# A change to a kernel

A Trainium2 kernel in raw Bass. Each change is traced through the code before it is run; then its result is given, and at the end why.

## The inputs

From the reference program:

~~~python
D_MODEL = 2048
BATCH = 1
SEQ = 256
DEPTH = 1
DEC_BATCH = 8
DEC_SEQ = 1
PAST_LEN = 1024
PAGE_SIZE = 128
N_ATTN_HEADS = 16
HEAD_DIM = 64
ATTN_WIDTH = N_ATTN_HEADS * HEAD_DIM
MOBA_BLOCK = 256
MOBA_TOPK = 3
Q_SWEEP = 16
D_INNER = D_MODEL
SSM_HEADDIM = 64
N_SSM_HEADS = D_INNER // SSM_HEADDIM
N_SSM_GROUPS = 8
D_STATE = 128
CONV_WIDTH = 4
CONV_DIM = D_INNER + 2 * N_SSM_GROUPS * D_STATE
SSD_CHUNK = 128
D_FF = -(-8 * D_MODEL // (3 * 256)) * 256
EPS = 1e-6
IN_PROJ_DIM = 3 * ATTN_WIDTH + D_INNER + CONV_DIM + N_SSM_HEADS + 2 * D_MODEL
kernel_name = "moba_mamba2_gated_parallel_decoder_step"
_drawn_inputs = setup_inputs
def setup_inputs(seed: int = 0) -> dict:
    key = jax.random.key(seed)
    ks = jax.random.split(key, 28)
    f32 = jnp.float32
    n_pages = PAST_LEN // PAGE_SIZE
    n_used = DEC_BATCH * n_pages
    n_phys = n_used + (n_used + 3) // 4
    def nrm(k, shape, scale=1.0):
        return scale * jax.random.normal(k, shape, f32)
    def gain(k, n):
        return 1.0 + 0.05 * jax.random.normal(k, (DEPTH, n), f32)
    page_table = jax.random.permutation(ks[6], n_phys)[:n_used].reshape(DEC_BATCH, n_pages).astype(jnp.int32)
    dt0 = jnp.exp(jax.random.uniform(ks[11], (DEPTH, N_SSM_HEADS), f32, math.log(1e-3), math.log(1e-1)))
    dt_bias = dt0 + jnp.log(-jnp.expm1(-dt0))
    a_log = jnp.log(jax.random.uniform(ks[12], (DEPTH, N_SSM_HEADS), f32, 1.0, 16.0))
    return {
        "x_prompt": nrm(ks[0], (BATCH, SEQ, D_MODEL)),
        "x_sample": nrm(ks[1], (DEC_BATCH, DEC_SEQ, D_MODEL)),
        "cache_k": nrm(ks[2], (DEPTH, n_phys, PAGE_SIZE, N_ATTN_HEADS, HEAD_DIM)),
        "cache_v": nrm(ks[3], (DEPTH, n_phys, PAGE_SIZE, N_ATTN_HEADS, HEAD_DIM)),
        "state_conv": nrm(ks[4], (DEPTH, DEC_BATCH, CONV_WIDTH - 1, CONV_DIM)),
        "state_ssm": nrm(ks[5], (DEPTH, DEC_BATCH, N_SSM_HEADS, SSM_HEADDIM, D_STATE), 0.3),
        "page_table": page_table,
        "norm_mix_pre": gain(ks[7], D_MODEL),
        "w_in": nrm(ks[8], (DEPTH, D_MODEL, IN_PROJ_DIM), D_MODEL ** -0.5),
        "conv_w": nrm(ks[9], (DEPTH, CONV_WIDTH, CONV_DIM), CONV_WIDTH ** -0.5),
        "conv_b": nrm(ks[10], (DEPTH, CONV_DIM), 0.01),
        "dt_bias": dt_bias,
        "a_log": a_log,
        "d_skip": 1.0 + 0.05 * jax.random.normal(ks[13], (DEPTH, N_SSM_HEADS), f32),
        "ssm_norm": gain(ks[14], D_INNER),
        "w_attn_out": nrm(ks[15], (DEPTH, ATTN_WIDTH, D_MODEL), ATTN_WIDTH ** -0.5),
        "w_ssm_out": nrm(ks[16], (DEPTH, D_INNER, D_MODEL), D_INNER ** -0.5),
        "w_out": nrm(ks[17], (DEPTH, D_MODEL, D_MODEL), D_MODEL ** -0.5),
        "norm_mix_post": gain(ks[18], D_MODEL),
        "norm_ffn_pre": gain(ks[19], D_MODEL),
        "w_gate": nrm(ks[20], (DEPTH, D_MODEL, D_FF), D_MODEL ** -0.5),
        "w_up": nrm(ks[21], (DEPTH, D_MODEL, D_FF), D_MODEL ** -0.5),
        "w_down": nrm(ks[22], (DEPTH, D_FF, D_MODEL), D_FF ** -0.5),
        "norm_ffn_post": gain(ks[23], D_MODEL),
    }
def setup_inputs(seed=0):
    import zlib
    import numpy as np
    out = dict(_drawn_inputs(seed))
    spreads = {}
    factors = {'conv_b': 3.569}
    for name, (base, spread) in spreads.items():
        noise = np.random.default_rng([zlib.crc32(name.encode()), seed]).standard_normal(out[name].shape)
        drawn = base * np.exp(spread * noise) if base else spread * noise
        out[name] = __import__('jax').numpy.asarray(drawn.astype(out[name].dtype))
    for name, factor in factors.items():
        out[name] = (out[name] * factor).astype(out[name].dtype)
    return out
~~~

## The kernel

This version passes the check below. Parts that the changes do not touch are left out, as marked.

~~~python
import concourse.bass as bass
from concourse import mybir
from contextlib import ExitStack
fp32 = mybir.dt.float32
f32r = mybir.dt.float32r
i32 = mybir.dt.int32
ALU = mybir.AluOpType
ACT = mybir.ActivationFunctionType
AX = mybir.AxisListType
P = 128
D = 2048
KT = D // P
TP = 256
# ... lines 14 to 17 left out
AW = HEADS * HD
AT = AW // P
# ... lines 20 to 23 left out
CT = XT + 2 * NG
# ... lines 25 to 34 left out
COL_Q, COL_Z, COL_X, COL_DT, COL_GA, COL_GS = 0, 3072, 5120, 9216, 9248, 11296
KG = 8
RING = 4
LAG = 3
def bass_hybrid_decoder_layer(nc, a, o):
    ctx = ExitStack()
    with ctx:
# ... lines 42 to 64 left out
        conv_k = keep("conv_k", [P, 4, CT])
        conv_bias = keep("conv_bias", [P, CT])
# ... lines 67 to 81 left out
        K = 1024
        M0 = (room_end - arena - 16 * K) // 64 * 64
        attn = at("attn", [P, AT, T], fp32, M0)
        tails = at("tails", [P, CT, 3 + NB], fp32, M0 + AT * T * 4)
# ... lines 86 to 101 left out
        att_pt = at("att_pt", [P, 2, 3 * P], fp32, A2 + 11 * K)
# ... lines 103 to 105 left out
        conv_in = at("conv_in", [P, 2, 3 + TP + 4 * NB], fp32, A2 + 17 * K + 64)
        conv_out = at("conv_out", [P, 2, TP + 4 * NB], fp32, A2 + 19 * K + 512)
# ... lines 108 to 134 left out
        zs = at("zs", [P, XT, NB], fp32, M0 + AT * T * 4)
# ... lines 136 to 151 left out
        a_hi = at("a_hi", [P, AT, T], f32r, F0)
        a_lo = at("a_lo", [P, AT, T], f32r, F0 + AT * T * 4)
# ... lines 154 to 166 left out
        side = [ctx.enter_context(nc.psum_tensor(f"side{n}", [P, 512], fp32)) for n in range(4)]
# ... lines 168 to 172 left out
        class Phase:
            made = []
            def __init__(self, ws, col, kt, pairs, hi, lo, per=2):
# ... lines 176 to 178 left out
                self.lag = min(LAG, 2 * self.loads - 1)
# ... lines 180 to 182 left out
                self.iters = pairs // per
                assert pairs % per == 0 and (self.load0 % 2 == 0) and self.pair0 % 2 in (0, 1)
                assert self.iters == 1 or (per * self.loads % RING == 0 and per % 2 == 0)
# ... lines 186 to 188 left out
        ph_xbc = Phase([w_in], COL_X, KT, 16, x_hi, x_lo)
# ... lines 190 to 192 left out
        ph_ao = Phase([w_ao], 0, AT, 8, a_hi, a_lo, per=4)
# ... lines 194 to 198 left out
        free_out = [sem("free_out0"), sem("free_out1")]
        (hi_done, lo_done, mm_done, consts_in, pages_in, state_in, consts_made, x_in, x_tr, x_cp, nrm_sq, nrm_mm,
         nrm_sd, nrm_rs, h_mul, h_hi, h_lo, tok_tr, tok_out, cst_tr, cst_cp, qk_staged, v_staged, s_mm, s_masked,
         s_max, s_nmax, s_exp, s_rcp, s_norm, pt_mm, pt_cp, pv_mm, attn_cp, conv_st, conv_step, conv_tanh,
         xbc_done, tail_cp, dt_act, dt_dve, dt_tr, dt_tok, dt_sum, dt_ac, dt_de, xb_tr, r_mm, cb_mm, seg_done,
# ... lines 204 to 208 left out
         x1_in, ff_tanh, ff_hi, ff_lo, y2_done, y_tr, y_cp, y_out, cs_out, y_cp2, o_scaled, f_scaled, qb_in, pz_done, vm_done) = [sem(n) for n in (
            "hi_done lo_done mm_done consts_in pages_in state_in consts_made x_in x_tr x_cp nrm_sq nrm_mm "
            "nrm_sd nrm_rs h_mul h_hi h_lo tok_tr tok_out cst_tr cst_cp qk_staged v_staged s_mm s_masked "
            "s_max s_nmax s_exp s_rcp s_norm pt_mm pt_cp pv_mm attn_cp conv_st conv_step conv_tanh xbc_done "
# ... lines 213 to 225 left out
        def wait(eng, s, v):
            if not isinstance(v, int) or v > 0:
                eng.wait_ge(s, v)
        def then(eng, ins, s, v):
            ins.then_inc(s, 1)
            eng.wait_ge(s, v)
# ... lines 232 to 237 left out
        def blocks(eng, ph, step, evac=None, before=None, side_work=None):
            n = 2 * ph.loads
            def previous(i, j):
                par = (ph.pair0 + j - 1) % 2
                evac(ph.per * i + j - 1, par, (ph.pair0 + j - 1 - par) // 2 + ph.per // 2 * i)
            def body(i, first):
                for j in range(ph.per):
                    for q in range(n):
                        step(i, j, q, j * n + q)
                        if q == ph.lag - 1 and j == 0:
                            first()
                        elif q == ph.lag - 1 and evac:
                            previous(i, j)
                        if side_work:
                            side_work(i, j * n + q)
            body(0, before or (lambda: None))
            if ph.iters > 1:
                with eng.Fori(1, ph.iters) as i:
                    body(i, (lambda: previous(i, 0)) if evac else (lambda: None))
            end = ph.pairs - 1
            par = (ph.pair0 + end) % 2
            return (lambda: evac(end, par, (ph.pair0 + end - par) // 2)) if evac else None
        def none_free(ph):
            total = ph.pair0 + ph.pairs
            return [2 * ((total + 1) // 2), 2 * (total // 2)]
        CW = TP + 4 * NB
        def news(t, n):
            return t[:, n, TP + 3:TP + 3 + 4 * NB].rearrange("p (b w) -> p b w", w=4)
        def one(t, k):
            return t[:, bass.ds(k, 1)].rearrange("p o t -> p (o t)")
        def tok_dst(n):
            if n < 8:
                dst = (ktok, vtok)[n // 4][:, (n // 2) % 2, (n % 2) * 512:(n % 2) * 512 + 512]
                return dst, side[n % 4][:, :]
            return stok[:, (n - 8) * 512:(n - 7) * 512], side[n % 4][0:NB, :]
# ... lines 273 to 278 stand in the diff
        def y_dst(n):
            m, c = n // 3, n % 3
            rows = P if c < 2 else NB
            return ytok[0:rows, c, m * 512:(m + 1) * 512], side[n % 4][0:rows, :]
        block = ctx.enter_context(nc.Block())
        @block.sync
        def _(sp):
            def vec(ap):
                return ap.rearrange("(k p) -> p k", p=P)
            for c in range(2):
                sp.dma_start(xtok[:, c, :], a["x_prompt"][0, c * P:(c + 1) * P, :]).then_inc(x_in, 16)
            sp.dma_start(xtok[0:NB, 2, :], a["x_sample"][:, 0, :]).then_inc(x_in, 16)
            def load(ph, i, l):
                j, kg = l // ph.loads, l % ph.loads
                kts = min(KG, ph.kt - KG * kg)
                s = (ph.load0 + l) % RING
                w = ph.ws[j % len(ph.ws)]
                pair = (ph.per * i + j) if len(ph.ws) == 1 else i
                src = w[kg * KG * P:(kg * KG + kts) * P, bass.ds(ph.col + 256 * pair, 256)]
                wait(sp, lo_done, 2 * (ph.load0 + ph.per * ph.loads * i + l - RING) + 2)
                sp.dma_start(raw[:, s, 0:kts, :], src.rearrange("(k p) n -> p k n", p=P)).then_inc(loaded[s], 16)
            def weights(ph, side_work=None):
                def body(i):
                    for l in range(ph.per * ph.loads):
                        load(ph, i, l)
                        if side_work:
                            side_work(i, l)
                body(0)
                if ph.iters > 1:
                    with sp.Fori(1, ph.iters) as i:
                        body(i)
            with nc.allow_non_contiguous_dma(reason="per-channel vectors"):
                for n, g in enumerate(("norm_mix_pre", "norm_mix_post", "norm_ffn_pre", "norm_ffn_post", "ssm_norm")):
                    sp.dma_start(gains[:, n, :], vec(a[g][0])).then_inc(consts_in, 16)
                for n in range(4):
                    sp.dma_start(conv_k[:, n, :], vec(a["conv_w"][0, n])).then_inc(consts_in, 16)
                sp.dma_start(conv_bias[:, :], vec(a["conv_b"][0])).then_inc(consts_in, 16)
# ... lines 316 to 336 left out
            weights(ph_xbc)
# ... lines 338 to 356 left out
            def page_in(cache, b, g, freed, v):
                pg = sp.value_load(pages[0:1, bass.ds(NPG * b + g, 1)], min_val=0, max_val=a["cache_k"].shape[1] - 1)
                src = cache[bass.ds(pg, 1)].rearrange("g p n -> p g n")
                wait(sp, freed, v)
                sp.dma_start(kv[:, g % 4:g % 4 + 1, :], src).then_inc(kv_in[g % 4], 16)
            def k_in(b, g):
                if g == 0:
                    src = q_row[bass.ds(b, 1), :].rearrange("o n -> (o n)").partition_broadcast(P)
                    dst = qb[:, bass.ds(b % 2, 1), :].rearrange("p o n -> p (o n)")
                    if not (isinstance(b, int) and b == 0):
# ... lines 367 to 369 left out
            def k_side(ph):
                def side_work(i, l):
                    for m in (2 * l, 2 * l + 1):
                        at_ = earlier(i, m, SP_LAG, 8)
                        if at_:
                            k_in(*kpage(ph, *at_))
                        elif ph is ph_ga:
                            k_in(NB // 2 - 1, m + 8 - SP_LAG)
                return side_work
# ... lines 379 to 386 left out
            def state_rows(x, b, r):
                return x[bass.ds(b, 1), r * 512:(r + 1) * 512, :].rearrange("o (t p) n -> p (o t) n", p=P)
# ... lines 389 to 392 left out
            def state_load(i, m):
                b, r = 2 * i + m // 4, m % 4
                src = state_rows(hs, b, r)
                rows = bc_row[bass.ds(b, 1), :, r * 256:(r + 1) * 256].rearrange("o w n -> (o w) n")
# ... lines 397 to 415 left out
            for l in range(2):
                z_items(ph_z.iters, l, SP_LAG)
            for m in (6, 7):
                state_store(ph_z.iters - 1, m)
# ... lines 420 to 444 left out
        def _(gp):
            made = [0]
            def made_one(ins):
                made[0] += 1
                then(gp, ins, consts_made, made[0])
# ... lines 450 to 464 left out
            made_one(gp.memset(conv_in[:, :, 0:3], 0.0))
            gp.wait_ge(consts_in, 16 * 14)
            made_one(gp.tensor_scalar(out=conv_k[:, :, :], in0=conv_k[:, :, :], scalar1=0.5, scalar2=None,
                                      op0=ALU.mult))
            made_one(gp.tensor_scalar(out=conv_bias[:, :], in0=conv_bias[:, :], scalar1=0.5, scalar2=None,
                                      op0=ALU.mult))
# ... lines 471 to 478 left out
                                       base=-HEADS * b, pattern=[[-1, HEADS]], channel_multiplier=1)
                made_one(ins)
            assert made[0] == CONSTS
            for par in range(2):
                gp.wait_ge(free_out[par], none_free(ph_qkv)[par])
            gp.wait_ge(cst_cp, 8)
            def stage_qk(i):
                for w in range(2):
                    ins = gp.tensor_copy(qk_head[:, w:w + 1, :],
                                         qkv[:, bass.ds(i + AT * w, 1), 0:TP])
                ins.then_inc(qk_staged, 1)
            def stage_v(i):
                wait(gp, pv_mm, 2 * i)
                gp.tensor_copy(v_head[:, :, :], vtok[:, :, bass.ds(P * i, P)]).then_inc(v_staged, 1)
            def conv_pair(i, j):
# ... lines 494 to 500 stand in the diff
                    t = 4 * i + 2 * j + n
                    gp.wait_ge(free_out[(ph_xbc.pair0 + j) % 2], base + n + 1)
                    gp.tensor_copy(tails[:, bass.ds(t, 1), 0:3], conv_in[:, n:n + 1, TP:TP + 3])
                    gp.tensor_copy(tails[:, bass.ds(t, 1), 3:3 + NB],
                                   news(conv_in, n)[:, :, 3:4].rearrange("p b o -> p o b")).then_inc(tail_cp, 1)
            stage_qk(0)
# ... lines 507 to 514 stand in the diff
                conv_pair(i, 1)
            xbc_iter(0, True)
            with gp.Fori(1, ph_xbc.iters - 1) as i:
                xbc_iter(i, True)
            xbc_iter(ph_xbc.iters - 1, False)
            gp.wait_ge(dt_de, 2)
            gp.wait_ge(xb_cp[0], 8)
            gp.wait_ge(xb_cp[1], 4)
            def by_head(x):
                return x.rearrange("p (h d) -> p h d", d=HD)
            for g in range(NG):
                for c in range(2):
                    wait(gp, fin_mm, g)
                    w = dend[:, c, 4 * g:4 * g + 4].unsqueeze(2).to_broadcast([P, 4, HD])
                    then(gp, gp.tensor_tensor(out=by_head(xw1[:, c]), in0=by_head(xdt[:, c, g * 256:(g + 1) * 256]),
                                              in1=w, op=ALU.mult), xw_done, 2 * g + c + 1)
                w = cdec[:, 4 * g:4 * g + 4].unsqueeze(2).to_broadcast([P, 4, HD])
                gp.tensor_tensor(out=by_head(xw[:, :]), in0=by_head(xw1[:, 0]), in1=w, op=ALU.mult).then_inc(xwf_done, 1)
# ... lines 533 to 535 left out
            then(gp, gp.memset(expand[:, :], 1.0), ex_made, 1)
            then(gp, gp.affine_select(out=expand[:, :], in_=expand[:, :], compare_op=ALU.is_ge, fill=0.0, base=0,
                                      pattern=[[1, D]], channel_multiplier=-HD), ex_made, 2)
            then(gp, gp.affine_select(out=expand[:, :], in_=expand[:, :], compare_op=ALU.is_ge, fill=0.0,
                                      base=HD - 1, pattern=[[-1, D]], channel_multiplier=HD), ex_made, 3)
            def k_times_q(i):
                for n in range(2):
                    b = 2 * i + n
                    gp.wait_ge(qb_in, 16 * b + 16)
                    for g in range(NPG):
                        s = g % 4
                        gp.wait_ge(kv_in[s], 16 * (2 * b + g // 4 + 1))
                        gp.tensor_tensor(out=kv[:, s], in0=kv[:, s], in1=qb[:, n], op=ALU.mult).then_inc(k_mul, 1)
# ... lines 549 to 552 left out
            def place_p(b):
                cols = sc[:, 0:NPG, bass.ds(b, 1), :].rearrange("p g b h -> p g (b h)")
                if not isinstance(b, int):
                    gp.wait_ge(v_mm, NPG * b)
                    then(gp, gp.tensor_copy(pz[:, :, bass.ds(HEADS * b - HEADS, HEADS)],
                                            zero[:, :].unsqueeze(2).to_broadcast([P, NPG, HEADS])), pz_done, 2 * b + 1)
                gp.tensor_copy(pz[:, :, bass.ds(HEADS * b, HEADS)], cols).then_inc(pz_done, 1)
            then(gp, gp.memset(pz[:, :, :], 0.0), pz_done, 1)
# ... lines 561 to 564 left out
        def _(act):
            def func(out, in_, f=ACT.Copy, **kw):
                return nc.scalar.activation(out, in_, f, **kw)
            def hi_of(ph):
                def step(i, j, q, qq):
                    s, n, kts = (ph.load0 + qq // 2) % RING, qq % 2, k_tiles(ph, q)
                    if n == 0:
                        act.wait_ge(loaded[s], 16 * ((ph.load0 + qq // 2) // RING + 1 + ph.per * ph.loads // RING * i))
                    wait(act, mm_done, block_no(ph, i, qq) - RING + 1)
                    func(w_hi[:, (2 * ph.load0 + qq) % RING, 0:kts], raw[:, s, 0:kts, n * P:(n + 1) * P])\
                        .then_inc(hi_done, 1)
                return step
# ... lines 577 to 596 left out
            def qkv_evac(pr, par, gen):
                for n in range(2):
                    act.wait_ge(mm_done, last_block(ph_qkv, pr, n))
                    func(one(qkv, 2 * pr + n), gemm_ps[2 * par + n][:, 0:T]).then_inc(free_out[par], 1)
            def dt_evac(pr, par, gen):
                act.wait_ge(mm_done, last_block(ph_dt, pr, 1))
                func(dt_raw[:, :], gemm_ps[2 * par][0:SH, 0:T]).then_inc(free_out[par], 2)
            last = blocks(act, ph_qkv, hi_of(ph_qkv), qkv_evac)
            last = blocks(act, ph_dt, hi_of(ph_dt), dt_evac, last)
            last()
            for n in range(0, 14, 2):
                act.wait_ge(tok_tr, n + 1)
                func(*tok_dst(n)).then_inc(tok_cp[0], 1)
            def conv_evac(pr, par, gen):
                for n in range(2):
                    t = 2 * pr + n
                    act.wait_ge(mm_done, last_block(ph_xbc, pr, n))
                    act.wait_ge(conv_st, t + 1)
                    wait(act, tail_cp, t - 1)
# ... lines 616 to 648 stand in the diff
            then(act, func(dt_w[:, 2, :], dt_w[:, 1, :], ACT.Ln, bias=1.0), dt_act, 3)
            then(act, func(heads_c[:, 2:3], heads_c[:, 1:2], ACT.Exp), dt_act, 4)
            act.wait_ge(dt_dve, 3)
            func(dt_w[:, 3, 0:NB], dt_w[:, 4, TP:T]).then_inc(dt_act, 1)
            func(dt_w[:, 3, NB:2 * NB], dt_w[:, 5, TP:T], ACT.Exp).then_inc(dt_act, 1)
            act.wait_ge(dt_ac, 2)
            func(dend[:, :, :], dend[:, :, :], ACT.Exp).then_inc(dt_de, 1)
            func(cdec[:, :], side[1][:, 3 * SH:4 * SH], ACT.Exp).then_inc(dt_de, 1)
            for n in range(12):
                c, m = n // 6, n % 6
                if m >= 4:
                    act.wait_ge(xb_tr, n + 1)
                    func(btok[:, c, (m - 4) * 512:(m - 3) * 512], side[n % 4][:, :]).then_inc(xb_cp[1], 1)
            def fin_copy(g):
                act.wait_ge(fin_mm, g + 1)
                wait(act, fin_out, 16 * g)
# ... lines 665 to 692 left out
            def gate_evac(ph, gate):
                def evac(pr, par, gen):
                    for n in range(2):
                        act.wait_ge(mm_done, last_block(ph, pr, n))
                        func(one(gate, 2 * pr + n), gemm_ps[2 * par + n][:, 0:T], ACT.Tanh, scale=0.5)\
                            .then_inc(free_out[par], 1)
                return evac
            act.wait_ge(ct_out, 32)
            last = blocks(act, ph_gs, hi_of(ph_gs), gate_evac(ph_gs, gate_s))
            last = blocks(act, ph_ga, hi_of(ph_ga), gate_evac(ph_ga, gate_a), last)
            last()
            act.wait_ge(p_sub, 1)
            func(sc[:, :, :, :], sc[:, :, :, :], ACT.Exp, scale=SCALE).then_inc(p_exp, 1)
            def z_evac(pr, par, gen):
# ... lines 707 to 711 left out
            def state_act(i, m):
# ... lines 713 to 715 left out
                for t in range(4):
                    ins = func(stx[:, t, :], bc[:, s, 0, (t // 2) * P:(t // 2 + 1) * P],
                               scale=xdts[:, 4 * r + t, bass.ds(b, 1)])
                ins.then_inc(stx_done, 1)
            act.wait_ge(sx_mul, 1)
            blocks(act, ph_z, hi_of(ph_z), z_evac, None, state_act)()
            act.wait_ge(v_cp, 1)
            act.wait_ge(attn_cp, AT)
            for k in range(AT):
# ... lines 725 to 740 left out
            def so_evac(pr, par, gen):
# ... lines 742 to 745 left out
            def copy_evac(ph, dst):
                def evac(pr, par, gen):
                    for n in range(2):
                        act.wait_ge(mm_done, last_block(ph, pr, n))
                        func(one(dst, 2 * pr + n), gemm_ps[2 * par + n][:, 0:T]).then_inc(free_out[par], 1)
                return evac
            blocks(act, ph_ao, hi_of(ph_ao), None, None, norm_act)
            blocks(act, ph_so, hi_of(ph_so), so_evac)()
            blocks(act, ph_o, hi_of(ph_o), copy_evac(ph_o, mo))()
# ... lines 755 to 759 left out
            def ff_evac(pr, par, gen):
# ... lines 761 to 764 left out
                else:
                    for n in range(2):
                        act.wait_ge(free_out[par], 2 * gen + n + 1)
                        func(one(g_hi, pr - 1 + n), glu[:, 2, n, :]).then_inc(ff_hi, 1)
            blocks(act, ph_ff, hi_of(ph_ff), ff_evac)()
            blocks(act, ph_dn, hi_of(ph_dn), copy_evac(ph_dn, fo))()
# ... lines 771 to 775 left out
        def _(dve):
            v = nc.vector
            def mul(out, x, y):
                return v.tensor_tensor(out, x, y, ALU.mult)
            def stt(out, x, scalar, y, op0, op1):
                return v.scalar_tensor_tensor(out=out, in0=x, scalar=scalar, in1=y, op0=op0, op1=op1)
            def lo_of(ph):
                def step(i, j, q, qq):
                    s, n, kts = (ph.load0 + qq // 2) % RING, qq % 2, k_tiles(ph, q)
                    w = (2 * ph.load0 + qq) % RING
                    dve.wait_ge(hi_done, block_no(ph, i, qq) + 1)
                    v.tensor_tensor(w_lo[:, w, 0:kts], raw[:, s, 0:kts, n * P:(n + 1) * P],
                                    w_hi[:, w, 0:kts].bitcast(fp32), ALU.subtract).then_inc(lo_done, 1)
                return step
# ... lines 790 to 795 left out
            def scale_by_norm(dst, src, n, gain, done):
                dve.wait_ge(nrm_sd, n + 1)
                then(dve, v.reciprocal(stat_r[:, :], stat[:, :]), nrm_rs, n + 1)
                for k in range(KT):
                    ins = stt(dst[:, k, :], src[:, k, :], gains[:, gain, k:k + 1], stat_r[:, :], ALU.mult, ALU.mult)
                    ins.then_inc(*done)
            def x_lo_from(src, hi, lo, done, n, count):
                for k in range(count):
                    dve.wait_ge(done[0], n + k + 1)
                    v.tensor_tensor(lo[:, k, :], src[:, k, :], hi[:, k, :].bitcast(fp32), ALU.subtract)\
                        .then_inc(done[1], 1)
            dve.wait_ge(consts_made, CONSTS)
            squares(xT, 0, (x_cp, 0))
            scale_by_norm(xT, xT, 0, 0, (h_mul, 1))
            x_lo_from(xT, x_hi, x_lo, (h_hi, h_lo), 0, KT)
            blocks(dve, ph_qkv, lo_of(ph_qkv))
            blocks(dve, ph_dt, lo_of(ph_dt))
            for n in range(1, 14, 2):
# ... lines 814 to 828 stand in the diff
                    x = one(xbc, t)
# ... lines 830 to 838 stand in the diff
                         s_masked, 2 * i + x + 1)
                    for m, cols in enumerate((slice(0, P), slice(P, 3 * P))):
# ... lines 841 to 855 stand in the diff
            then(dve, v.tensor_tensor(dt_w[:, 4, :], dt_w[:, 3, :], dt_w[:, 2, :], ALU.add), dt_dve, 2)
            then(dve, v.tensor_scalar(dt_w[:, 5, :], dt_w[:, 4, :], heads_c[:, 2:3], -1.0, ALU.mult, ALU.mult),
                 dt_dve, 3)
            dve.wait_ge(dt_tr, 1)
            then(dve, v.tensor_copy(dtok[:, :, :, :].rearrange("p k c h -> p (k c h)"), side[0][:, 0:P]), dt_tok, 1)
            dve.wait_ge(dt_sum, 1)
            then(dve, v.tensor_copy(acum[:, :, :].rearrange("p c h -> p (c h)"), side[1][:, 0:2 * SH]), dt_ac, 1)
            v.tensor_tensor(dend[:, :, :].rearrange("p c h -> p (c h)"), side[1][:, 2 * SH:4 * SH],
                            acum[:, :, :].rearrange("p c h -> p (c h)"), ALU.subtract).then_inc(dt_ac, 1)
            for n in range(12):
                c, m = n // 6, n % 6
                if m < 4:
                    dve.wait_ge(xb_tr, n + 1)
                    w = dtok[:, 0, c, 8 * m:8 * m + 8].unsqueeze(2).to_broadcast([P, 8, HD])
                    v.tensor_tensor(xdt[:, c, m * 512:(m + 1) * 512].rearrange("p (h d) -> p h d", d=HD),
                                    side[n % 4][:, :].rearrange("p (h d) -> p h d", d=HD), w, ALU.mult)\
# ... lines 872 to 882 left out
            def ssd_y(s):
                g, c = s // 2, s % 2
                dve.wait_ge(y_mm, s + 1)
                for t in range(2):
                    x = xbc[:, 2 * g + t, c * P:(c + 1) * P]
                    ins = stt(x, x, dskip[:, 2 * g + t:2 * g + t + 1], gemm_ps[c][:, t * P:(t + 1) * P],
                              ALU.mult, ALU.add)
# ... lines 890 to 910 left out
            then(dve, mul(qk, qk, own_qk[:, 1, :]), own_mul, 1)
            then(dve, v.tensor_reduce(out=m_w[0:NB, 0, 0:HEADS], in_=qk.rearrange("p (h d) -> p h d", d=HD), axis=AX.X,
                                      op=ALU.add), own_sum, 1)
            then(dve, v.tensor_copy(sc[:, NPG], dmask[:, :].unsqueeze(2).to_broadcast([P, NB, HEADS])), own_sum, 2)
            v.tensor_tensor(sc[0:NB, NPG], sc[0:NB, NPG],
                            m_w[0:NB, 0, 0:HEADS].unsqueeze(1).to_broadcast([NB, NB, HEADS]), ALU.add)\
                .then_inc(own_put, 1)
            def k_sum(b, g):
                dve.wait_ge(k_mul, NPG * b + g + 1)
                v.tensor_reduce(out=sc[:, g, bass.ds(b, 1), :].rearrange("p o h -> p (o h)"),
                                in_=kv[:, g % 4].rearrange("p (h d) -> p h d", d=HD), axis=AX.X, op=ALU.add)\
                    .then_inc(k_red, 1)
            def k_sums(ph):
                def side_work(i, m):
                    at_ = earlier(i, m, 2, 8)
                    if at_:
                        k_sum(*kpage(ph, *at_))
                    elif ph is ph_ga:
                        k_sum(NB // 2 - 1, m + 6)
                return side_work
            blocks(dve, ph_gs, lo_of(ph_gs), None, None, k_sums(ph_gs))
            blocks(dve, ph_ga, lo_of(ph_ga), None, None, k_sums(ph_ga))
# ... lines 933 to 935 left out
            step = [0]
            def sel(ins):
                step[0] += 1
                then(dve, ins, sel_dve, step[0])
            scp = sc[:, :, :, :].rearrange("p g b h -> p g (b h)")
            for n in range(2):
                sel(v.tensor_reduce(out=m_w[:, 2 * n:2 * n + 2, :],
                                    in_=side[n][:, :].rearrange("p (k u x) -> p k x u", u=2, x=P), axis=AX.X,
                                    op=ALU.add))
# ... lines 945 to 949 left out
            sel(v.tensor_scalar(rest, m_w[:, 3, :], -1.0, 1.0, ALU.mult, ALU.add))
# ... lines 951 to 954 left out
            for n in range(NBLK):
                drop = (rest if n == 0 else m_w[:, n, :]).unsqueeze(1).to_broadcast([P, 2, P])
                sel(stt(scp[:, 2 * n:2 * n + 2], drop, NEG, scp[:, 2 * n:2 * n + 2], ALU.mult, ALU.add))
# ... lines 958 to 960 left out
            then(dve, v.tensor_reduce(out=m_w[:, 6, 0:1], in_=side[2][:, 0:P], axis=AX.X, op=ALU.max), max_dve, 2)
            v.tensor_scalar(m_w[:, 7, :], ident[:, :], m_w[:, 6, 0:1], None, ALU.mult).then_inc(max_dve, 1)
# ... lines 963 to 966 left out
            v.tensor_reduce(out=m_w[:, 8, :], in_=scp.rearrange("p g x -> p x g"), axis=AX.X, op=ALU.add)\
                .then_inc(p_sum, 1)
            dve.wait_ge(p_mm, 1)
            then(dve, v.reciprocal(m_w[:, 9, :], side[0][:, 0:P]), p_rcp, 1)
            mul(scp, scp, m_w[:, 9, :].unsqueeze(1).to_broadcast(every)).then_inc(p_done, 1)
            def z_evac(pr, par, gen):
                for n in range(2):
                    t = 2 * pr + n
                    dve.wait_ge(z_tanh, t + 1)
                    then(dve, stt(tmp[:, n, :], sq[:, n, :], 1.0, gemm_ps[2 * par + n][:, 0:T], ALU.add, ALU.mult),
                         free_out[par], 2 * gen + n + 1)
                    x = one(xbc, t)
                    v.tensor_copy(one(zs, t), tmp[:, n, TP:T])
                    stt(x[:, 0:TP], tmp[:, n, 0:TP], 0.5, x[:, 0:TP], ALU.mult, ALU.mult).then_inc(u_done, 1)
            def state_step(i, m):
                b, r, s, n = 2 * i + m // 4, m % 4, m % 2, 8 * i + m
                dve.wait_ge(stx_done, n + 1)
                for t in range(4):
                    ins = stt(st[:, s, t, :], st[:, s, t, :], scal[:, 4 * r + t, bass.ds(NB + b, 1)], stx[:, t, :],
                              ALU.mult, ALU.add)
                then(dve, ins, st_new, n + 1)
                cb = bc[:, s, 1, :].rearrange("p (g n) -> p g n", g=2).unsqueeze(2).to_broadcast([P, 2, 2, P])
                then(dve, mul(stx[:, :, :].rearrange("p (g t) n -> p g t n", g=2),
                              st[:, s].rearrange("p (g t) n -> p g t n", g=2), cb), st_prod, n + 1)
                v.tensor_reduce(out=ysam[:, 4 * r:4 * r + 4, bass.ds(b, 1)].rearrange("p t o -> p (t o)"),
                                in_=stx[:, :, :], axis=AX.X, op=ALU.add).then_inc(st_sum, 1)
            blocks(dve, ph_z, lo_of(ph_z), z_evac, None, state_step)()
            dve.wait_ge(v_mm, NB * NPG + 1)
            for n in range(2):
                own = hmask[:, 8 * n:8 * n + 8].unsqueeze(2).to_broadcast([P, 8, HD])
                v.tensor_tensor(vm[:, n * 512:(n + 1) * 512].rearrange("p (h d) -> p h d", d=HD),
                                side[n][:, :].rearrange("p (h d) -> p h d", d=HD), own, ALU.mult).then_inc(vm_done, 1)
# ... lines 999 to 1001 left out
            then(dve, mul(xn, xn, dskip[:, :].unsqueeze(2).to_broadcast([P, XT, NB])), ysam_done, 1)
            then(dve, v.tensor_tensor(xn, xn, ysam[:, :, :], ALU.add), ysam_done, 2)
            then(dve, mul(xn, xn, zs[:, :, :]), ysam_done, 3)
            then(dve, v.tensor_scalar(xn, xn, 0.5, None, ALU.mult), ysam_done, 4)
            dve.wait_ge(v_mm, NB * NPG + 2)
            v.tensor_copy(attn[:, :, TP:T], side[2][:, 0:AT * NB].rearrange("p (k b) -> p k b", b=NB)).then_inc(v_cp, 1)
            x_lo_from(attn, a_hi, a_lo, (a_hi_done, a_lo_done), 0, AT)
# ... lines 1009 to 1018 left out
            def norm_dve(i, qq):
                B = 8 * i + qq
                if 0 <= B - 5 < NG:
                    g = B - 5
                    dve.wait_ge(un_sd, g + 1)
                    then(dve, v.reciprocal(un[:, g % 4, :], un[:, g % 4, :]), un_rs, g + 1)
                    for t in (2 * g, 2 * g + 1):
                        stt(xbc[:, t, :], xbc[:, t, :], gains[:, 4, t:t + 1], un[:, g % 4, :], ALU.mult, ALU.mult)\
# ... lines 1027 to 1029 left out
            def ao_evac(pr, par, gen):
                for n in range(2):
                    t = one(gate_a, 2 * pr + n)
                    dve.wait_ge(mm_done, last_block(ph_ao, pr, n))
                    stt(t, t, 1.0, gemm_ps[2 * par + n][:, 0:T], ALU.add, ALU.mult).then_inc(free_out[par], 1)
            def so_evac(pr, par, gen):
                for n in range(2):
# ... lines 1037 to 1039 left out
                    then(dve, stt(gs, gs, 1.0, gemm_ps[2 * par + n][:, 0:T], ALU.add, ALU.mult),
                         free_out[par], 2 * gen + n + 1)
                    v.tensor_tensor(gs, gs, ga, ALU.add).then_inc(ao_sum, 1)
                for n in range(2):
                    t = 2 * pr + n
                    dve.wait_ge(ao_hi, t + 1)
                    stt(one(m_lo, t), one(gate_s, t), 0.5, one(m_hi, t).bitcast(fp32), ALU.mult, ALU.subtract)\
                        .then_inc(ao_lo, 1)
            last = blocks(dve, ph_ao, lo_of(ph_ao), ao_evac, None, norm_dve)
            blocks(dve, ph_so, lo_of(ph_so), so_evac, last)()
            blocks(dve, ph_o, lo_of(ph_o))
            for par in range(2):
                dve.wait_ge(free_out[par], none_free(ph_o)[par])
            squares(mo, 1)
            scale_by_norm(mo, mo, 1, 1, (o_scaled, 1))
            for k in range(KT):
                dve.wait_ge(x_cp, KT + k + 1)
                dve.wait_ge(o_scaled, k + 1)
                v.tensor_tensor(x1[:, k, :], x1[:, k, :], mo[:, k, :], ALU.add).then_inc(x1_done, 1)
# ... lines 1059 to 1061 left out
            def ff_evac(pr, par, gen):
                other = 1 - par
                if par == ph_ff.pair0 % 2:
                    for n in range(2):
                        dve.wait_ge(ff_tanh, pr + n + 1)
                        stt(glu[:, 1, n, :], glu[:, 0, n, :], 1.0, gemm_ps[2 * par + n][:, 0:T], ALU.add, ALU.mult)\
                            .then_inc(free_out[par], 1)
                else:
                    for n in range(2):
                        dve.wait_ge(mm_done, last_block(ph_ff, pr, n))
                        dve.wait_ge(free_out[other], 2 * (gen - ph_ff.pair0 % 2) + n + 1)
                        stt(glu[:, 2, n, :], glu[:, 1, n, :], 0.5, gemm_ps[2 * par + n][:, 0:T], ALU.mult, ALU.mult)\
                            .then_inc(free_out[par], 1)
# ... lines 1075 to 1080 left out
            blocks(dve, ph_ff, lo_of(ph_ff), ff_evac)()
            blocks(dve, ph_dn, lo_of(ph_dn))
            for par in range(2):
                dve.wait_ge(free_out[par], none_free(ph_dn)[par])
# ... lines 1085 to 1087 left out
            for k in range(KT):
                dve.wait_ge(f_scaled, k + 1)
                v.tensor_tensor(x2[:, k, :], x2[:, k, :], fo[:, k, :], ALU.add).then_inc(y2_done, 1)
# ... lines 1091 to 1094 left out
        def _(pe):
# ... lines 1096 to 1099 left out
            def mm_of(ph, ready=None, base=0):
                def step(i, j, q, qq):
                    n, kg, kts = q % 2, q // 2, k_tiles(ph, q)
                    par = (ph.pair0 + j) % 2
                    if q == 0:
                        wait(pe, free_out[par], 2 * ((ph.pair0 + j) // 2 + ph.per // 2 * i))
                    pe.wait_ge(lo_done, block_no(ph, i, qq) + 1)
                    w = (2 * ph.load0 + qq) % RING
                    out = gemm_ps[2 * par + n][:, 0:T]
                    for k in range(kts):
                        x = kg * KG + k
                        if ready and n == 0 and j == 0 and isinstance(i, int) and i == 0:
                            pe.wait_ge(ready, base + x + 1)
                        mm(out, w_hi[:, w, k], ph.hi[:, x], start=(x == 0), stop=False)
                        mm(out, w_hi[:, w, k], ph.lo[:, x], start=False, stop=False)
                        ins = mm(out, w_lo[:, w, k], ph.hi[:, x], start=False, stop=(x == ph.kt - 1))
                    ins.then_inc(mm_done, 1)
                return step
# ... lines 1118 to 1142 left out
                    ins = turn(side[n % 4][:, u * 24:(u + 1) * 24], ctok[:, t * P:(t + 1) * P])
                ins.then_inc(cst_tr, 1)
            blocks(pe, ph_qkv, mm_of(ph_qkv, h_lo))
            blocks(pe, ph_dt, mm_of(ph_dt))
            pe.wait_ge(cst_cp, 8)
            for par in range(2):
                pe.wait_ge(free_out[par], none_free(ph_dt)[par])
            for n in range(14):
                wait(pe, tok_cp[n % 2], (n - 4) // 2 + 1)
                if n < 8:
                    for u in range(4):
                        src = qkv[:, AT * (1 + n // 4) + 4 * (n % 2) + u, (n // 2) % 2 * P:((n // 2) % 2 + 1) * P]
                        ins = turn(side[n % 4][:, u * P:(u + 1) * P], src)
                else:
                    for u in range(4):
                        ins = turn(side[n % 4][0:NB, u * P:(u + 1) * P], qkv[:, 4 * (n - 8) + u, TP:T])
# ... lines 1159 to 1197 stand in the diff
                pe.wait_ge(free_out[par], none_free(ph_xbc)[par])
            for w in range(2):
                for c in range(2):
                    ins = turn(side[0][:, (2 * w + c) * SH:(2 * w + c + 1) * SH], dt_w[:, 4 + w, c * P:(c + 1) * P])
            ins.then_inc(dt_tr, 1)
            pe.wait_ge(dt_tok, 1)
            for w, m in enumerate((upper, ones)):
                for c in range(2):
                    ins = mm(side[1][:, (2 * w + c) * SH:(2 * w + c + 1) * SH], m[:, :], dtok[:, 1, c, :],
                             start=True, stop=True)
            ins.then_inc(dt_sum, 1)
            pe.wait_ge(dt_de, 2)
            pe.wait_ge(xbc_done, CT)
            def copied(n):
                if n >= 0:
                    c, m = n // 6, n % 6
# ... lines 1214 to 1288 left out
            blocks(pe, ph_gs, mm_of(ph_gs))
            blocks(pe, ph_ga, mm_of(ph_ga))
# ... lines 1291 to 1303 left out
            def v_page(i, m):
# ... lines 1305 to 1308 left out
                for n in range(2):
                    ins = mm(side[n][:, :], pz[:, g, :], kv[:, g % 4, n * 512:(n + 1) * 512],
                             start=(isinstance(i, int) and i == 0 and m == 0), stop=False)
# ... lines 1312 to 1317 left out
            blocks(pe, ph_z, mm_of(ph_z), None, None, z_side)
# ... lines 1319 to 1323 left out
            for k in range(AT):
                ins = mm(side[2][:, k * NB:(k + 1) * NB], vm[:, k * P:(k + 1) * P], bsel[:, :], start=True, stop=True)
            ins.then_inc(v_mm, 1)
            def norm_pe(i, qq):
                if isinstance(i, int) and i == 0:
# ... lines 1329 to 1334 left out
            blocks(pe, ph_ao, mm_of(ph_ao, a_lo_done), None, None, norm_pe)
            blocks(pe, ph_so, mm_of(ph_so, u_lo))
            blocks(pe, ph_o, mm_of(ph_o, ao_lo))
# ... lines 1338 to 1344 left out
            blocks(pe, ph_ff, mm_of(ph_ff, h_lo, KT))
            blocks(pe, ph_dn, mm_of(ph_dn, ff_lo))
# ... lines 1347 to 1382 left out
~~~

## The check

Each version is built for the chip and then run in the instruction-level simulator with its race detector on. The run must end, and the outputs must be finite and agree with the reference within bounds. A version can fail by a data race, a semaphore race, a deadlock, NaN or inf, wrong values, a read of memory that it has not written, or a refusal by the build. The simulator fills memory that was never written with NaN and refuses most reads of bytes that still belong to an earlier tile.

## Change 1, to the kernel above

~~~diff
--- before.py
+++ after.py
@@ -273,6 +273,17 @@
         def earlier(i, m, lag, per):
             i, m = (i - 1, m - lag + per) if m < lag else (i, m - lag)
             return None if isinstance(i, int) and i < 0 else (i, m)
+        def beside(work):
+            def side_work(i, qq):
+                work(i, qq)
+                if not (isinstance(i, int) and i == 0):
+                    work(i - 1, qq + 8)
+            return side_work
+        def finish(work, last=None):
+            for pos in range(8, 16):
+                if pos == 8 + LAG - 1 and last:
+                    last()
+                work(ph_xbc.iters - 1, pos)
         SP_LAG = 4
         def kpage(ph, i, m):
             return (0 if ph is ph_gs else NB // 2) + i, m
@@ -494,7 +505,7 @@
                 base = (ph_xbc.pair0 + j) // 2 * 2 + 2 * i
                 for n in range(2):
                     t = 4 * i + 2 * j + n
-                    wait(gp, conv_step, 4 * t - 4)
+                    wait(gp, conv_step, 8 * (2 * i + j) + n - 1)
                     gp.tensor_copy(news(conv_in, n)[:, :, 0:3],
                                    state_t[:, bass.ds(t, 1)].rearrange("p o b w -> p (o b) w")).then_inc(conv_st, 1)
                 for n in range(2):
@@ -507,8 +518,8 @@
             for s in tok_cp:
                 gp.wait_ge(s, 7)
             def xbc_iter(i, more):
+                conv_pair(i, 0)
                 stage_v(i)
-                conv_pair(i, 0)
                 if more:
                     gp.wait_ge(s_mm, 2 * i + 2)
                     stage_qk(i + 1)
@@ -616,33 +627,35 @@
                     ps = gemm_ps[2 * par + n]
                     func(conv_in[:, n, 3:3 + TP], ps[:, 0:TP])
                     func(news(conv_in, n)[:, :, 3], ps[:, TP:T]).then_inc(free_out[par], 1)
-                for n in range(2):
-                    t = 2 * pr + n
-                    act.wait_ge(conv_step, 4 * t + 4)
-                    wait(act, xbc_done, t - 1)
+            def conv_act(pr):
+                for n in range(2):
+                    act.wait_ge(conv_step, 8 * pr + 7 + n)
+                    wait(act, xbc_done, 2 * pr + n - 1)
                     func(conv_th[:, n, :], conv_out[:, n, :], ACT.Tanh).then_inc(conv_tanh, 1)
             def attn_out(i):
                 act.wait_ge(pv_mm, 2 * i + 2)
                 func(attn[:, bass.ds(i, 1), 0:TP].rearrange("p o t -> p (o t)"), side[3][:, 0:TP]).then_inc(attn_cp, 1)
-            def attn_act(i, qq):
-                if qq == 1 and not (isinstance(i, int) and i == 0):
-                    attn_out(i - 1)
-                if qq in (4, 5):
-                    x = qq - 4
+            def attn_act(i, pos):
+                if pos in (5, 6):
+                    x = pos - 5
                     act.wait_ge(s_nmax, 2 * i + x + 1)
                     wait(act, s_norm, 2 * i - 1 + x)
                     for m, cols in enumerate((slice(0, P), slice(P, 3 * P))):
                         ins = func(att_s[:, x, cols], att_s[:, x, cols], ACT.Exp, scale=SCALE,
                                    bias=att_st[:, x, 2 + m:3 + m], accum_out=att_st[:, x, 4 + m:5 + m])
                     ins.then_inc(s_exp, 1)
-                if qq == 7:
-                    for x in range(2):
-                        act.wait_ge(pt_mm, 2 * i + x + 1)
-                        wait(act, pv_mm, 2 * i - 1 + x)
-                        func(att_pt[:, x, :], side[2][:, 0:3 * P]).then_inc(pt_cp, 1)
-            last = blocks(act, ph_xbc, hi_of(ph_xbc), conv_evac, None, attn_act)
-            last()
-            attn_out(AT - 1)
+                if pos in (9, 11):
+                    x = pos // 2 - 4
+                    act.wait_ge(pt_mm, 2 * i + x + 1)
+                    func(att_pt[:, x, :], side[2][:, 0:3 * P]).then_inc(pt_cp, 1)
+                if pos == 13:
+                    attn_out(i)
+                if pos == 7:
+                    conv_act(2 * i)
+                if pos == 11:
+                    conv_act(2 * i + 1)
+            last = blocks(act, ph_xbc, hi_of(ph_xbc), conv_evac, None, beside(attn_act))
+            finish(attn_act, last)
             act.wait_ge(free_out[ph_dt.pair0 % 2], none_free(ph_dt)[ph_dt.pair0 % 2])
             then(act, func(dt_w[:, 0, :], dt_raw[:, :], ACT.Abs, bias=heads_c[:, 0:1]), dt_act, 1)
             then(act, func(dt_w[:, 1, :], dt_w[:, 0, :], ACT.Exp, scale=-1.0), dt_act, 2)
@@ -814,15 +827,21 @@
                 dve.wait_ge(tok_tr, n + 1)
                 v.tensor_copy(*tok_dst(n)).then_inc(tok_cp[1], 1)
             def conv_evac(pr, par, gen):
-                for n in range(2):
-                    t = 2 * pr + n
-                    k = [conv_k[:, w, bass.ds(t, 1)] for w in range(4)]
-                    dve.wait_ge(free_out[par], 2 * gen + n + 1)
-                    then(dve, v.tensor_scalar(conv_out[:, n, :], conv_in[:, n, 0:CW], k[0], conv_bias[:, bass.ds(t, 1)],
-                                              ALU.mult, ALU.add), conv_step, 4 * t + 1)
-                    for w in range(1, 4):
-                        then(dve, stt(conv_out[:, n, 0:CW], conv_in[:, n, w:w + CW], k[w],
-                                      conv_out[:, n, 0:CW], ALU.mult, ALU.add), conv_step, 4 * t + 1 + w)
+                for w in range(4):
+                    for n in range(2):
+                        t = 2 * pr + n
+                        k = conv_k[:, w, bass.ds(t, 1)]
+                        if w == 0:
+                            wait(dve, xbc_done, t - 1)
+                            dve.wait_ge(free_out[par], 2 * gen + n + 1)
+                            ins = v.tensor_scalar(conv_out[:, n, :], conv_in[:, n, 0:CW], k, conv_bias[:, bass.ds(t, 1)],
+                                                  ALU.mult, ALU.add)
+                        else:
+                            dve.wait_ge(conv_step, 8 * pr + 2 * w + n - 1)
+                            ins = stt(conv_out[:, n, 0:CW], conv_in[:, n, w:w + CW], k, conv_out[:, n, 0:CW],
+                                      ALU.mult, ALU.add)
+                        ins.then_inc(conv_step, 1)
+            def conv_dve(pr):
                 for n in range(2):
                     t = 2 * pr + n
                     dve.wait_ge(conv_tanh, t + 1)
@@ -830,9 +849,9 @@
                     stt(x[:, 0:TP], conv_th[:, n, 0:TP], 1.0, conv_out[:, n, 0:TP], ALU.add, ALU.mult)
                     new = [z[:, n, TP + 3:TP + 3 + 4 * NB - 3:4] for z in (conv_th, conv_out)]
                     stt(x[:, TP:T], new[0], 1.0, new[1], ALU.add, ALU.mult).then_inc(xbc_done, 1)
-            def attn_dve(i, qq):
-                if qq in (3, 4):
-                    x = qq - 3
+            def attn_dve(i, pos):
+                if pos in (4, 5):
+                    x = pos - 4
                     dve.wait_ge(s_mm, 2 * i + x + 1)
                     wait(dve, pt_mm, 2 * i - 1 + x)
                     then(dve, v.tensor_tensor(att_s[:, x, :], side[x][:, 0:3 * P], cmask[:, :], ALU.add),
@@ -841,15 +860,20 @@
                         ins = v.tensor_reduce(out=att_st[:, x, m:m + 1], in_=att_s[:, x, cols], axis=AX.X, op=ALU.max)
                     then(dve, ins, s_max, 2 * i + x + 1)
                     v.tensor_scalar(att_st[:, x, 2:4], att_st[:, x, 0:2], -SCALE, None, ALU.mult).then_inc(s_nmax, 1)
-                if qq in (5, 6):
-                    x = qq - 5
+                if pos in (6, 7):
+                    x = pos - 6
                     dve.wait_ge(s_exp, 2 * i + x + 1)
                     then(dve, v.reciprocal(att_st[:, x, 6:8], att_st[:, x, 4:6]), s_rcp, 2 * i + x + 1)
                     for m, cols in enumerate((slice(0, P), slice(P, 3 * P))):
                         ins = v.tensor_scalar(att_s[:, x, cols], att_s[:, x, cols], att_st[:, x, 6 + m:7 + m], None,
                                               ALU.mult)
                     ins.then_inc(s_norm, 1)
-            blocks(dve, ph_xbc, lo_of(ph_xbc), conv_evac, None, attn_dve)()
+                if pos == 8:
+                    conv_dve(2 * i)
+                if pos == 12:
+                    conv_dve(2 * i + 1)
+            last = blocks(dve, ph_xbc, lo_of(ph_xbc), conv_evac, None, beside(attn_dve))
+            finish(attn_dve, last)
             dve.wait_ge(tail_cp, CT)
             dve.wait_ge(dt_act, 4)
             then(dve, v.tensor_scalar(dt_w[:, 3, :], dt_raw[:, :], heads_c[:, 0:1], 0.0, ALU.add, ALU.max), dt_dve, 1)
@@ -1159,39 +1183,32 @@
                 ins.then_inc(tok_tr, 1)
             for s in tok_cp:
                 pe.wait_ge(s, 7)
-            def attn_pe(i, qq):
-                if qq in (0, 1):
-                    x = qq
+            def attn_pe(i, pos):
+                if pos in (0, 1):
+                    x = pos
                     if x == 0:
                         pe.wait_ge(qk_staged, i + 1)
                     wait(pe, s_masked, 2 * i - 1 + x)
                     q, k = (qk_head[x * HD:(x + 1) * HD, w, :] for w in range(2))
                     mm(side[x][:, 0:P], q[:, 0:P], k[:, 0:P], start=True, stop=True)
                     mm(side[x][:, P:3 * P], q[:, P:TP], k[:, 0:TP], start=True, stop=True).then_inc(s_mm, 1)
-                if qq in (4, 5):
-                    x = qq - 4
+                if pos in (5, 7):
+                    x = pos // 2 - 2
                     pe.wait_ge(s_norm, 2 * i + x + 1)
                     wait(pe, pt_cp, 2 * i + x)
                     for m in range(3):
                         ins = turn(side[2][:, m * P:(m + 1) * P], att_s[:, x, m * P:(m + 1) * P])
                     ins.then_inc(pt_mm, 1)
-                if qq == 7:
+                if pos == 9:
                     pe.wait_ge(v_staged, i + 1)
-                    wait(pe, attn_cp, i)
                     for x in range(2):
                         pe.wait_ge(pt_cp, 2 * i + x + 1)
                         rows = slice(x * HD, (x + 1) * HD)
                         mm(side[3][rows, 0:TP], v_head[:, 0, rows], att_pt[:, x, 0:TP], start=True, stop=False)
                         mm(side[3][rows, P:TP], v_head[:, 1, rows], att_pt[:, x, TP:3 * P], start=False, stop=True)\
                             .then_inc(pv_mm, 1)
-            def xbc_step(ph):
-                step = mm_of(ph)
-                def both(i, j, q, qq):
-                    attn_pe(i, qq) if qq < 7 else None
-                    step(i, j, q, qq)
-                    attn_pe(i, qq) if qq == 7 else None
-                return both
-            blocks(pe, ph_xbc, xbc_step(ph_xbc))
+            blocks(pe, ph_xbc, mm_of(ph_xbc), None, None, beside(attn_pe))
+            finish(attn_pe)
             pe.wait_ge(dt_dve, 3)
             pe.wait_ge(attn_cp, AT)
             for par in range(2):
~~~

### Trace

1. Hunks in order.
 - Helpers: `beside` runs `work(i, qq)`, then `work(i - 1, qq + 8)`; `finish` runs positions 8 to 15 of the last trip, calling `last` at position 10.
 - GpSimd: the `conv_step` wait becomes `8 * (2 * i + j) + n - 1`; `stage_v(i)` moves behind `conv_pair(i, 0)`.
 - ScalarE: tanh leaves `conv_evac` for `conv_act` (positions 7, 11). Exp goes to 5, 6, the `att_pt` copies to 9, 11, `attn_out` to 13. The `pv_mm` wait before the copies is removed.
 - VectorE: taps interleave over n, with a new `xbc_done` wait; the gating moves to `conv_dve` (8, 12). Mask goes to 4, 5, normalise to 6, 7.
 - TensorE: scores at 0, 1, transposes at 5, 7, PV at 9, each now after the weight block. The `attn_cp` wait is removed.

2. Geometry. `ph_xbc` has 16 pairs, per 2, KT 16 over KG 8, so 2 loads, 4 blocks a pair, 8 blocks a trip, 8 trips. `lag` is min(3, 3) = 3. Pair 2i is evacuated at position 6 and pair 2i+1 at position 10. `finish` calls `last()` at 8+3-1 = 10, before `work`, as `blocks` calls evac before side work. Trip 0 skips the second call; the loop from 1 to 7 covers trips 0 to 6 for positions 8 to 15; `finish` covers trip 7. Every position occurs once per trip.

3. `conv_step` counts. Tap w, tile n of pair pr is increment 8pr+2w+n+1. A later tap waits for `8 * pr + 2 * w + n - 1`, exactly tap w-1 of the same n. For pr 0: w=1,n=0 waits 1; w=3,n=1 waits 6, which is w=2,n=1. For pr 15, w=3,n=1 waits 126, increment 120+4+1+1. The VectorE page says the DRAIN does not make a same-engine read after write safe; each later tap has a semaphore wait. `conv_act` waits 8pr+7+n, the final tap of n.

4. Can GpSimd overwrite `conv_in` while taps still read it? For pair pr it waits 8pr+n-1; the last tap of pair pr-1, tile n, is 8(pr-1)+7+n, the same number. For pr 0 the values are -1 and 0, skipped with nothing to protect. ScalarE's refill stands behind `conv_st` t+1, and its `tail_cp` t-1 wait keeps the tails' read. The tail copies still wait on `free_out` as before. The taps see the staged columns because ScalarE passed `conv_st` before raising `free_out`.

5. `conv_out` and `conv_th` reuse. Tap 0 of tile t waits `xbc_done` t-1, so tile t-2, same n, has been gated, and that gating followed its tanh. Program order supplies it: `conv_dve(2i)` at 8 precedes the evacuation at 10; `conv_dve(2i+1)` at 12 precedes the next trip's evacuation at 14. With pr 1, n 1 the wait is 2, and the count is already 2. `conv_act` waits the same value before rewriting `conv_th`, and `conv_dve` waits `conv_tanh` t+1, which also carries the final tap's completion. Neither buffer is exposed.

6. The removed `pv_mm` wait: can ScalarE overwrite `att_pt` while PV of trip i reads it? The next write is at absolute position 8i+17. At 8i+13 the same queue runs `attn_out(i)`, which waits `pv_mm` 2i+2, both heads. The ScalarE queue is strict FIFO, so the new copy stands behind that wait. For i=0: wait 2 at position 13, rewrite at 17.

7. The removed `attn_cp` wait: can PV of trip i+1 overwrite side[3] before `attn_out(i)` has read it? PV waits `pt_cp` 2(i+1)+1, incremented on ScalarE at 8i+17, after `attn_out(i)` at 8i+13 on the FIFO queue. So the increment orders that read before the write. Bank side[2]: transposes for x wait `pt_cp` 2i+x. For x=1 that is the copy of x=0, so the single bank has no reader left when refilled; the next trip's x=0 waits 2i+2.

8. The remaining attention buffers. Scores to side[x] wait `s_masked` 2i-1+x, the previous trip's mask. The mask's write of `att_s` waits `pt_mm` 2i-1+x, the previous transpose. Exp's accumulators wait `s_norm`; `att_st` columns 2 to 3 are rewritten only after VectorE has waited that head's earlier `s_exp`. `v_head` is still guarded by `pv_mm` 2i, `qk_head` by `s_mm` 2i+2.

9. Deadlock: TensorE at position 5, after block 5, waits for `s_norm` x=0, made by VectorE at 6. That needs hi block 6, which needs mm block 2, and the pair's evacuation, which needs block 3. Exp at 5 needs VectorE 4, which needs scores from position 0. All lie behind TensorE's position, so it clears. At 7 it waits for `s_norm` x=1 (VectorE 7, hi block 7, mm block 3) and for `pt_cp` 2i+1, ScalarE position 9. ScalarE gets there: hi 8 and 9 need mm 4 and 5, tanh at 7 needs taps from VectorE 6, and the transpose of position 5 is done.

10. At 9 TensorE waits for `pt_cp` 2i+2, ScalarE position 11. That passes hi 10 (mm 6), evacuation of pair 2i+1 (mm 7 and `conv_st`), and hi 11 (mm 7). At 11 the copy precedes `conv_act(2i+1)`. The `conv_st` comes from `conv_pair(i, 1)`, behind `stage_qk(i+1)`, whose `s_mm` 2i+2 came at position 1. SP's load for blocks 8 and 9 needs only lo of the load four earlier.

11. Does the GpSimd reorder close a cycle? `conv_pair(i, 0)` waits taps of position 8i+2 and `free_out` of 8i+6; `stage_v(i)` waits PV at 8i+1; its result is wanted at 8i+9, and `qk_staged` i+2 at 8i+8. ScalarE's evacuation at 8i+6 does not need TensorE past block 8i+3. The pair 2i+2 staging is wanted at 8i+14 and waits taps from 8i+10. Every supply precedes its demand.

12. Trip 7's end. TensorE at 7 waits `pt_cp` 15, from ScalarE in `finish` at 9, whose loop is already over. `last()` evacuates pair 15 at 10 on both engines; tanh at 11, gating at 12, giving `xbc_done` 32. `attn_out(7)` at 13 makes `attn_cp` 8, which TensorE waits for before reusing the side banks.

13. Semaphores and values. Each changed semaphore is raised by one engine in queue order with rising counts, so no wait can be met by another increment. The arithmetic per tile is the same taps, tanh and gating in the same order; no operand changes engine. Lines aliasing the attention area are left out, but no lifetime reaches beyond the waits that follow the phase.

14. Forecast: the riskiest access is the PV write to side[3] without `attn_cp`; the `pt_cp` wait, raised behind `attn_out` on a FIFO queue, closes it. No fault was found on the printed lines, so the version is expected to pass.

Verdict before the run: it passes the check (chance of passing: 88 in 100).

### Result

The version passed the check.

## Why change 1 passed

A near version failed with a data race:

~~~text
RaceCondition: Single-core race (core 0)
WRITE(conv_out_89) without proper synchronization with prior op READ(conv_out_89) which is DVE instruction #140, but this WRITE is only synchronized with DVE instructions through #136.
Prior Instruction I-5425 : DVE TensorScalarPtr out=[dt.float32@xbc_80_set:R[DVE_tmp_5423][[8448, 128], [1, 256]]] in=[dt.float32@conv_th_90_set:[[576, 128], [1, 256]], 1, dt.float32@conv_out_89_set:[[576, 128], [1, 256]]] op0=AluOpType.add reverse0=False op1=AluOpType.mult reverse1=False apply_transpose=False is_tensor_scalar_addr=False is_scalar_tensor_tensor=True is_tensor_tensor_scan=False negate_second_output=False 
[cut]
~~~

From that version to this one:

~~~diff
--- before.py
+++ after.py
@@ -280,6 +280,8 @@
                     work(i - 1, qq + 8)
             return side_work
-        def finish(work):
+        def finish(work, last=None):
             for pos in range(8, 16):
+                if pos == 8 + LAG - 1 and last:
+                    last()
                 work(ph_xbc.iters - 1, pos)
         SP_LAG = 4
@@ -654,6 +656,5 @@
                     conv_act(2 * i + 1)
             last = blocks(act, ph_xbc, hi_of(ph_xbc), conv_evac, None, beside(attn_act))
-            last()
-            finish(attn_act)
+            finish(attn_act, last)
             act.wait_ge(free_out[ph_dt.pair0 % 2], none_free(ph_dt)[ph_dt.pair0 % 2])
             then(act, func(dt_w[:, 0, :], dt_raw[:, :], ACT.Abs, bias=heads_c[:, 0:1]), dt_act, 1)
@@ -832,4 +833,5 @@
                         k = conv_k[:, w, bass.ds(t, 1)]
                         if w == 0:
+                            wait(dve, xbc_done, t - 1)
                             dve.wait_ge(free_out[par], 2 * gen + n + 1)
                             ins = v.tensor_scalar(conv_out[:, n, :], conv_in[:, n, 0:CW], k, conv_bias[:, bass.ds(t, 1)],
@@ -871,6 +873,6 @@
                 if pos == 12:
                     conv_dve(2 * i + 1)
-            blocks(dve, ph_xbc, lo_of(ph_xbc), conv_evac, None, beside(attn_dve))()
-            finish(attn_dve)
+            last = blocks(dve, ph_xbc, lo_of(ph_xbc), conv_evac, None, beside(attn_dve))
+            finish(attn_dve, last)
             dve.wait_ge(tail_cp, CT)
             dve.wait_ge(dt_act, 4)
~~~

The riskiest place is the reuse of `conv_out`. The gating that reads it now sits in `conv_dve`, while tap 0 of the next pair, which writes the same `conv_out[:, n, :]`, is issued from `conv_evac` on the same engine.

`wait(dve, xbc_done, t - 1)` closes it: increment t-1 belongs to tile t-2, the previous user of slot n.

The near version lacks that line. Its message names a DVE read by the gating (`op0=add`, `op1=mult`, 256 columns) and a write synchronized only through #136, short of #140. The read addresses `xbc` through a register, so it likely comes from the loop body. The writer is likely a tap 0, though the message does not print it. The Vector page makes the same point for read-after-write: queue order alone is not completion.

The moved `last()` belongs with the wait. Called before `finish`, pair 15's tap 0 for t=30 would wait for `xbc_done` 29. That count comes from `conv_dve(14)`, later on the same queue: a hang (not run). At position 10, `conv_dve(14)` at 8 comes first.

The removed `pv_mm` and `attn_cp` waits are covered by `attn_out(i)` at position 13, ahead of the next `att_pt` copy on ScalarE's queue.

On a chip. No chip run of this version is shown, and a pass in the simulator leaves that open.

The trace in hindsight. The forecast was right. Step 5 decided it: it found `xbc_done` t-1 and the issue order of gating at 8 before taps at 10. Step 12 gives the position that keeps this order in the final trip.

One sentence in step 5 is false: "With pr 1, n 1 the wait is 2, and the count is already 2". Issue order guarantees no such count; the earlier wait for t=2 guarantees only 1. The near run shows that, without the wait, a gating read of `conv_out` can be unsynchronized with a later write; its message does not name the pair.

The recounted numbers of steps 2, 3, 4, 6, 7 and 9 to 12 hold. The pass settles, for the simulator, the deadlock walk of steps 9 to 11. Step 13 leaned on left-out lines for aliasing.

To carry over. When a consumer is delayed but still issued before the same engine next writes its buffer, look for a semaphore wait on that consumer, or an explicit drain, before the write. Also check that the drained last iteration still issues the consumer before that wait.
